# A change to a kernel

A Trainium2 kernel in Tile. Each change is traced through the code before it is run; then its result is given, and at the end why.

## The inputs

From the reference program:

~~~python
D_MODEL = 1024
BATCH = 1
SEQ = 256
DEPTH = 1
GRID_W = 64
CTX_LEN = 256
HEAD_DIM = 64
ROPE_THETA = 10000.0
NORM_EPS = 1e-6
Q_BLOCK = 128
DIFF_HEADS = 4
DIFF_V_DIM = 2 * HEAD_DIM
DIFF_WIDTH = DIFF_HEADS * DIFF_V_DIM
GQA_Q_HEADS = 8
GQA_KV_HEADS = 2
GQA_GROUP = GQA_Q_HEADS // GQA_KV_HEADS
GQA_WIDTH = GQA_Q_HEADS * HEAD_DIM
MIX_WIDTH = DIFF_WIDTH + GQA_WIDTH
GQA_KV_WIDTH = GQA_KV_HEADS * HEAD_DIM
IN_COLS = 3 * DIFF_WIDTH + GQA_WIDTH + 2 * GQA_KV_WIDTH
_IN_SPLITS = (DIFF_WIDTH, 2 * DIFF_WIDTH, 3 * DIFF_WIDTH,
              3 * DIFF_WIDTH + GQA_WIDTH, 3 * DIFF_WIDTH + GQA_WIDTH + GQA_KV_WIDTH)
PEER_HEADS = 8
PEER_N_KEYS = 128
PEER_N_EXPERTS = PEER_N_KEYS * PEER_N_KEYS
PEER_QUERY_DIM = 256
PEER_HALF = PEER_QUERY_DIM // 2
PEER_TOPK = 16
PEER_CHUNK = 128
DEPTH_2 = 2
MIX_WIDTH_2 = D_MODEL
FOURIER_WIDTH = MIX_WIDTH_2 // 2
N_HEADS = (MIX_WIDTH_2 - FOURIER_WIDTH) // HEAD_DIM
N_KV_HEADS = 2
KV_GROUP = N_HEADS // N_KV_HEADS
BLOCK = 128
def setup_inputs(seed=0):
    out = dict(first_inputs(seed))
    for name, value in second_inputs(seed + 1).items():
        if name != "x":
            out[name + "_2"] = value
    return out
def setup_inputs(seed=0):
    import zlib
    import numpy as np
    out = dict(_drawn_inputs(seed))
    spreads = {}
    factors = {'norm1_g': 8.0,
     'norm2_g': 8.0,
     'diff_lq1': 8.0,
     'diff_lq2': 3.224,
     'diff_subln_g': 7.713,
     'gqa_q_norm_g': 8.0,
     'gqa_k_norm_g': 8.0,
     'peer_wq': 3.511,
     'peer_subkeys': 3.488,
     'peer_u': 3.946,
     'peer_v': 3.521,
     'norm1_2': 3.694,
     'b_fourier_2': 3.774,
     'q_norm_2': 8.0,
     'k_norm_2': 8.0,
     'sink_2': 8.0,
     'g_fourier_out_2': 6.167,
     'g_attn_out_2': 5.327,
     'norm2_2': 5.524,
     'conv_b_2': 5.462}
    for name, (base, spread) in spreads.items():
        noise = np.random.default_rng([zlib.crc32(name.encode()), seed]).standard_normal(out[name].shape)
        drawn = base * np.exp(spread * noise) if base else spread * noise
        out[name] = __import__('jax').numpy.asarray(drawn.astype(out[name].dtype))
    for name, factor in factors.items():
        out[name] = (out[name] * factor).astype(out[name].dtype)
    return out
~~~

## The kernel

This version passes the check below. Parts that the changes do not touch are left out, as marked.

~~~python
import math
from contextlib import ExitStack
import concourse.bass as bass
import concourse.tile as tile
from concourse import mybir
from concourse._compat import with_exitstack
F32 = mybir.dt.float32
F32R = mybir.dt.float32r
BF16 = mybir.dt.bfloat16
U32 = mybir.dt.uint32
AF = mybir.ActivationFunctionType
OP = mybir.AluOpType
AX = mybir.AxisListType
PSUM = bass.MemoryType.PSUM
D = 1024
T = 256
NL = 2
NFT = 22
EPS = 1e-6
PRIO = 100
NEG = -3.0e38
# ... lines 22 to 29 stand in the diff
ROWS = {}
_o = 0
for _n, _w in (("gqn", 64), ("gkn", 64), ("lq1", 64), ("lk1", 64), ("lq2", 64), ("lk2", 64),
               ("qn2", 128), ("kn2", 128), ("sink", 16)):
    ROWS[_n] = (_o, _w)
    _o += _w
NROWS = _o
CONST = {}
_o = 0
for _n, _w in (("ident", 128), ("iota", 128), ("rope_a_c", 128), ("rope_a_s", 128), ("rope_b_c", 128),
               ("rope_b_s", 128), ("mask", 256)):
# ... lines 41 to 48 stand in the diff
    nc = tc.nc
    dbg = dbg or {}
    ve, sc, te, gp, sy = nc.vector, nc.scalar, nc.tensor, nc.gpsimd, nc.sync
    cp = ctx.enter_context(tc.tile_pool(name="cp", bufs=1))
    sm = ctx.enter_context(tc.tile_pool(name="sm", bufs=4))
    dp = ctx.enter_context(tc.tile_pool(name="dp", bufs=1, space=bass.MemoryType.DRAM))
    RW = "tile"
    pacc = ctx.enter_context(tc.tile_pool(name="pacc", bufs=4, space=PSUM))
    pps = ctx.enter_context(tc.tile_pool(name="pps", bufs=4, space=PSUM))
    def dump(name, ap):
        if name in dbg:
            sy.dma_start(dbg[name], ap)
# ... lines 61 to 68 stand in the diff
    def con(n):
        o, w = CONST[n]
        return cst[:, o:o + w]
    ident = con("ident")
    halfneg = cp.tile([128, 16], F32, name="halfneg")
    ve.memset(halfneg, -0.5)
    junk = cp.tile([128, 512], BF16, name="junk")
    cur = {}
    def streams(pool, nraw, nsplit):
        cur["pool"], cur["raw"], cur["split"] = pool, nraw, nsplit
    def load_raw(src, shape=None, tag="raw", bufs=None, q=None):
        raw = cur["pool"].tile([128, 1024], F32, name="raw", tag=tag, bufs=bufs or cur["raw"])
        dst = raw if shape is None else raw.rearrange("p (a b) -> p a b", a=shape)
        (q or sy).dma_start(dst, src)
        return raw
    def split(raw):
        hi = cur["pool"].tile([128, 1024], F32R, name="whi", bufs=cur["split"])
        lo = cur["pool"].tile([128, 1024], F32R, name="wlo", bufs=cur["split"])
        with tc.high_priority(PRIO):
            sc.activation(hi, raw, AF.Copy)
            ve.tensor_tensor(lo, raw, hi.bitcast(F32), op=OP.subtract)
        return hi, lo
    def load_w(src, shape=None):
        return split(load_raw(src, shape))
    def mm3(ps, whi, wlo, mhi, mlo, start, stop):
        te.matmul(ps, whi, mhi, start=start, stop=False)
        te.matmul(ps, whi, mlo, start=False, stop=False)
        te.matmul(ps, wlo, mhi, start=False, stop=stop)
    def rows_acc(accs, kts, weights, shi, slo, tail=2):
        last = len(kts) - 1
        def part(i, wt, t):
            hi, lo = wt
            for n in range(2):
                mm3(accs[t, n], shi(kts[i], t), slo(kts[i], t), hi[:, n * 512:(n + 1) * 512],
                    lo[:, n * 512:(n + 1) * 512], i == 0, i == last)
# ... lines 104 to 111 left out
    def new_accs():
        return {(t, n): pacc.tile([128, 512], F32, name="acc") for t in range(2) for n in range(2)}
    def rstd_of(ss, n, width):
        ms = sm.tile([128, 16], F32, name="ms")
        r = sm.tile([128, 16], F32, name="rs")
        ve.tensor_scalar(ms[:, :n], ss, 1.0 / width, EPS, op0=OP.mult, op1=OP.add)
        gp.tensor_tensor(r[:, :n], ms[:, :n], halfneg[:, :n], op=OP.pow)
        return r[:, :n]
    def chunk_sq(ss4, x3, t, n):
        sc.activation(junk, x3[:, t, n * 512:(n + 1) * 512], AF.Square, scale=1.0 / 32.0,
# ... lines 122 to 135 left out
    def transpose_split(pool, src, nb, dhi, dlo, scale, shift=None, diag=None):
        for b0 in range(0, nb, 2):
            ps = pps.tile([128, 2, T], F32, name="ps")
# ... lines 139 to 170 left out
    def norm_T(xn, x3, r, dhi, dlo, pool, scale, shift=None):
        scale_rows(xn, x3, r, 0, D)
        transpose_split(pool, lambda t, b: xn[:, t, b * 128:(b + 1) * 128], 8, dhi, dlo, scale, shift)
    def rope(pool, dst, src, tabc, tabs, H, a, half):
        s4 = src.rearrange("p (h a z i) -> p h a z i", h=H, a=a, z=2)
        t2 = pool.tile([128, 512], F32, name="rt2", bufs=1)[:, :H * 64]
        t1 = pool.tile([128, 512], F32, name="rt1", bufs=1)[:, :H * 64]
        t24 = t2.rearrange("p (h a z i) -> p h a z i", h=H, a=a, z=2)
        tb = tabs.rearrange("p (a z i) -> p a z i", a=a, z=2)
        ve.tensor_tensor(t1.rearrange("p (h d) -> p h d", h=H), src.rearrange("p (h d) -> p h d", h=H),
                         tabc.unsqueeze(1).to_broadcast([128, H, 64]), op=OP.mult)
        for z in range(2):
            for ai in range(a):
                ve.tensor_tensor(t24[:, :, ai, z, :], s4[:, :, ai, 1 - z, :],
                                 tb[:, ai, z, :].unsqueeze(1).to_broadcast([128, H, half]), op=OP.mult)
        t13 = t1.rearrange("p (h d) -> p h d", h=H)
        t23 = t2.rearrange("p (h d) -> p h d", h=H)
        ve.tensor_tensor(dst, t13, t23, op=OP.add)
    def gain_tab(pool, gain, tc_, ts_, a, half, name):
        c = pool.tile([128, 2, 64], F32, name=name + "c")
        s = pool.tile([128, 2, 64], F32, name=name + "s")
        ve.tensor_tensor(c, tc_.rearrange("p (t d) -> p t d", t=2), gain.unsqueeze(1).to_broadcast([128, 2, 64]), op=OP.mult)
        for ai in range(a):
            for z in range(2):
                o = (ai * 2 + z) * half
                g = (ai * 2 + 1 - z) * half
                ve.tensor_tensor(s[:, :, o:o + half], ts_.rearrange("p (t d) -> p t d", t=2)[:, :, o:o + half],
                                 gain[:, g:g + half].unsqueeze(1).to_broadcast([128, 2, half]), op=OP.mult)
        return c, s
    def head_rstd(pool, src, H):
        sq = pool.tile([128, 512], F32, name="sq", bufs=1)[:, :H * 64]
        sc.activation(sq, src, AF.Square)
        hs = sm.tile([128, 16], F32, name="hs")
        ve.tensor_reduce(hs[:, :H], sq.rearrange("p (h d) -> p h d", h=H), axis=AX.X, op=OP.add)
        return rstd_of(hs[:, :H], H, 64)
    def scale_heads(dst, src, r, H):
        ve.tensor_tensor(dst, src, r.unsqueeze(2).to_broadcast([128, H, 64]), op=OP.mult)
    def bcast_cols(dst, colap):
        for hh in range(2):
            ps = pps.tile([128, 4, 128], F32, name="ps")
            for b in range(4):
                te.matmul(ps[:, b, :], colap(hh * 4 + b).to_broadcast([128, 128]), ident, start=True, stop=True)
            sc.activation(dst[:, hh * 512:(hh + 1) * 512], ps, AF.Copy)
    modT = cp.tile([128, 48, 2], F32, name="modT")
    a2 = cp.tile([128, 8], F32, name="a2")
    p2s = ExitStack()
    p2 = p2s.enter_context(tc.tile_pool(name="p2", bufs=1, side="right", reuse_waits=RW))
    x1s = ExitStack()
    x_sb = x1s.enter_context(tc.tile_pool(name="x1p", bufs=1, side="right", reuse_waits=RW)).tile([128, 2, D], F32, name="x_sb")
    with ExitStack() as b1:
        streams(b1.enter_context(tc.tile_pool(name="st1", bufs=1)), 3, 2)
        p1 = b1.enter_context(tc.tile_pool(name="p1", bufs=1))
        p1w = b1.enter_context(tc.tile_pool(name="p1w", bufs=2))
        sT = p1.tile([128, 8, 32], F32, name="sT")
        gp.memset(sT, 0.0)
        sc.activation(sT[:, :, 0:2], col("cc", 0, 16).rearrange("p (k r) -> p k r", r=2), AF.Silu)
        mraw = {}
        def mod_load(n, pool, bufs, q):
            mraw[n] = []
            for j in range(4):
                raw = pool.tile([128, 2, 512], F32, name="mraw", bufs=bufs)
                q.dma_start(raw, w_mod[j * 256:(j + 1) * 256, n * 512:(n + 1) * 512].rearrange("(k p) f -> p k f", p=128))
                mraw[n].append(raw)
        def mod_mm(n):
            ps = pacc.tile([128, 512], F32, name="acc")
            for kt in range(8):
                g = kt % 4
                te.matmul(ps[32 * g:32 * g + 32, :], sT[:, kt, :], mraw[n][kt // 2][:, kt % 2, :],
                          start=(kt < 4), stop=(kt >= 4))
            del mraw[n]
            mr = p1w.tile([128, 512], F32, name="mr", bufs=1)
            sc.activation(mr, ps, AF.Copy)
            ps2 = pps.tile([128, 4, 4, 32], F32, name="ps")
            for b in range(4):
                te.transpose(ps2[:, b], mr[:, b * 128:(b + 1) * 128], ident)
            m2 = sm.tile([128, 4, 2], F32, name="m2")
            ve.tensor_reduce(m2, ps2[:, :, :, 0:2].rearrange("p b g r -> p b r g"), axis=AX.X, op=OP.add)
# ... lines 248 to 267 stand in the diff
                for t in range(2):
                    for n in range(2):
                        chunk_sq(ss4, src, t, n)
                dg = diags(rstd_halves(ss4), 2)
                for b0 in range(0, 8, 2):
                    ps = pps.tile([128, 2, T], F32, name="ps")
                    for b in range(2):
                        for t in range(2):
# ... lines 276 to 295 stand in the diff
        lsum = p1.tile([128, 2], F32, name="lsum")
        lam = p1.tile([128, 1], F32, name="lam")
        for i, (a, b) in enumerate((("lq1", "lk1"), ("lq2", "lk2"))):
            ve.tensor_tensor(lw, row(a), row(b), op=OP.mult)
            ve.tensor_reduce(lsum[:, i:i + 1], lw, axis=AX.X, op=OP.add)
        sc.activation(lsum, lsum, AF.Exp)
        ve.tensor_scalar(lam, lsum[:, 0:1], lsum[:, 1:2], 0.8 - 0.6 * math.exp(0.0), op0=OP.subtract, op1=OP.add)
        gqc, gqs = gain_tab(p1, row("gqn"), con("rope_a_c"), con("rope_a_s"), 2, 16, "gq")
        gkc, gks = gain_tab(p1, row("gkn"), con("rope_a_c"), con("rope_a_s"), 2, 16, "gk")
        rac = con("rope_a_c").rearrange("p (t d) -> p t d", t=2)
        ras = con("rope_a_s").rearrange("p (t d) -> p t d", t=2)
        qz = p1b.tile([128, 4, 2, T], F32, name="qz")
        kT = p1b.tile([128, 4, 2 * T], F32, name="kT")
        gqz = p1b.tile([128, 4, 2, T], F32, name="gqz")
        gkT = p1b.tile([128, 2 * T], F32, name="gkT")
        vv = p1b.tile([128, 4, 512], F32, name="vv")
        gv = p1b.tile([128, 4, 128], F32, name="gv")
# ... lines 313 to 341 stand in the diff
            q = p1w.tile([128, 8, 64], F32, name="prot")
            rope(p1w, q, raw, rac[:, t, :], ras[:, t, :], 8, 2, 16)
            ps = pps.tile([128, 4, 128], F32, name="ps")
            qf = q.rearrange("p h d -> p (h d)")
            for h in range(4):
# ... lines 347 to 367 stand in the diff
            sc.activation(vv[:, key_slot(t), :], accs[t], AF.Copy)
        mod_next(8)
        accs = project(1536, 512, (0, 1))
        for t in range(2):
            raw = p1w.tile([128, 512], F32, name="praw")
            sc.activation(raw, accs[t], AF.Copy)
            r = head_rstd(p1w, raw, 8)
# ... lines 375 to 384 stand in the diff
            ve.tensor_scalar(gqz[0:64, :, 0, t * 128:(t + 1) * 128], ps[0:64], 0.125, None, op0=OP.mult)
            sc.activation(gqz[64:128, :, 1, t * 128:(t + 1) * 128], ps[64:128], AF.Copy, scale=0.125)
        mod_next(9)
        accs = project(2048, 256, (0, 1, 2, 3))
        psk = pps.tile([128, 4, 128], F32, name="ps")
        for t in range(4):
            raw = p1w.tile([128, 128], F32, name="pkraw")
            sc.activation(raw, accs[t][:, 0:128], AF.Copy)
            ve.tensor_copy(gv[:, key_slot(t), :], accs[t][:, 128:256])
            r = head_rstd(p1w, raw, 2)
            k1 = p1w.tile([128, 2, 64], F32, name="pk1")
            if t < 2:
                rope(p1w, k1, raw, gkc[:, t, :], gks[:, t, :], 2, 2, 16)
            else:
                ve.tensor_tensor(k1, raw.rearrange("p (h d) -> p h d", h=2),
                                 row("gkn").unsqueeze(1).to_broadcast([128, 2, 64]), op=OP.mult)
            k2 = p1w.tile([128, 2, 64], F32, name="pk2")
            scale_heads(k2, k1, r, 2)
            te.transpose(psk[:, key_slot(t), :], k2.rearrange("p h d -> p (h d)"), ident)
        sc.activation(gkT, psk.rearrange("p a b -> p (a b)"), AF.Copy)
        mod_next(10)
        dump("qz", qz)
        dump("kT", kT)
# ... lines 408 to 410 left out
        o_cat = p2.tile([128, 2, D], F32, name="o_cat", tag="h2hi")
        pa = b1.enter_context(tc.tile_pool(name="pa", bufs=2))
        def softmax_p(lhsT, rhs, name):
            ps = pps.tile([128, 512], F32, name="ps")
            te.matmul(ps, lhsT, rhs, start=True, stop=True)
# ... lines 416 to 419 left out
            sc.activation(p, ps, AF.Exp, bias=m, accum_out=s)
# ... lines 421 to 423 left out
        def p_transpose(p, i):
            ps = pacc.tile([128, 4, 128], F32, name="acc")
            for k in range(4):
                te.transpose(ps[:, k, :], p[:, k * 128:(k + 1) * 128], ident)
# ... lines 428 to 433 left out
        for t in range(2):
            od = pacc.tile([128, 4, 128], F32, name="acc")
            for h in range(4):
                pr = [softmax_p(qz[:, h, i, t * 128:(t + 1) * 128], kT[:, h, :], "pp") for i in range(2)]
# ... lines 438 to 446 left out
            of = pa.tile([128, 4, 128], F32, name="of", bufs=1)
# ... lines 448 to 452 left out
            ve.tensor_tensor(o_cat[:, t, 0:512].rearrange("p (h d) -> p h d", h=4), of,
                             r.unsqueeze(2).to_broadcast([128, 4, 128]), op=OP.mult)
        mod_next(11)
        for t in range(2):
            for w in range(2):
                og = pacc.tile([128, 4, 128], F32, name="acc")
                rr = sm.tile([128, 4], F32, name="rr")
                for j in range(4):
# ... lines 461 to 463 left out
                    for k in range(4):
                        te.matmul(og[:, j, :], pt[:, k, :], gv[:, k, :], start=(k == 0), stop=(k == 3))
                ve.tensor_tensor(o_cat[:, t, 512 + w * 256:768 + w * 256].rearrange("p (j d) -> p j d", j=4),
                                 og[:, :, w * 64:(w + 1) * 64], rr.unsqueeze(2).to_broadcast([128, 4, 64]), op=OP.mult)
        dump("o_cat", o_cat)
        ve.scalar_tensor_tensor(a2, modT[:, 32:40, 0], 1.0, col("norm2_g", 0, 8), op0=OP.add, op1=OP.mult)
        s08 = p1.tile([128, 1], F32, name="s08")
        ve.tensor_scalar(s08, col("subln"), 1.0 - (0.8 - 0.6 * math.exp(0.0)), None, op0=OP.mult)
        oh = hhi[:, :, 0:T]
        ol = hlo[:, :, 0:T]
        transpose_split(pa, lambda t, b: o_cat[:, t, b * 128:(b + 1) * 128], 8, hhi, hlo,
# ... lines 475 to 477 left out
        bcast_cols(g1b, lambda b: modT[:, 16 + b, 0:1])
        accs = new_accs()
        rows_acc(accs, list(range(8)), lambda kt: load_w(w_out[kt * 128:(kt + 1) * 128, :]),
                 lambda kt, t: oh[:, kt, t * 128:(t + 1) * 128], lambda kt, t: ol[:, kt, t * 128:(t + 1) * 128])
        for t in range(2):
            for n in range(2):
                tmp = pa.tile([128, 512], F32, name="gtmp")
                ve.tensor_tensor(tmp, accs[t, n], g1b[:, n * 512:(n + 1) * 512], op=OP.mult)
                xs = x_sb[:, t, n * 512:(n + 1) * 512]
                ve.tensor_tensor(xs, xs, tmp, op=OP.add)
                chunk_sq(ss_x, x_sb, t, n)
        dump("x1", x_sb)
    IA = 88
    sy.dma_start(x_dram, x_sb)
    with ExitStack() as b2:
# ... lines 493 to 495 left out
        idx = p2.tile([128, 3, T], F32, name="idx")
        h2hi = p2.tile([128, 8, T], F32R, name="h2hi")
        h2lo = p2.tile([128, 8, T], F32R, name="h2lo")
        with tc.tile_pool(name="nt2", bufs=1, reuse_waits=RW) as nt:
            xn = nt.tile([128, 2, D], F32, name="xn")
            norm_T(xn, x_sb, rstd_halves(ss_x), h2hi, h2lo, nt, lambda b: a2[:, b:b + 1], lambda b: modT[:, 24 + b, 0:1])
        x1s.close()
# ... lines 503 to 509 stand in the diff
        def wstat_first(srcs, mhi, mlo, ps):
            wts = [load_w(a_) for a_ in srcs]
            for k0 in range(0, 8, 2):
                for (hi, lo), o in zip(wts, ps):
                    for k in (k0, k0 + 1):
                        mm3(o, hi[:, k * 128:(k + 1) * 128], lo[:, k * 128:(k + 1) * 128], mhi[:, k, :], mlo[:, k, :], k == 0, k == 7)
        qps = {}
        for g in range(3):
            qps[g] = pacc.tile([128, T], F32, name="acc")
        wstat_first([wq[g] for g in range(3)], h2hi, h2lo, [qps[g] for g in range(3)])
# ... lines 520 to 526 stand in the diff
        iota16 = con("iota")[:, 0:16]
        def routing():
            for t in range(2):
                s = pr.tile([128, 16, 128], F32, name="s")
                for g in range(4):
                    ps = pps.tile([128, 4, 128], F32, name="ps")
                    for k in range(4):
                        te.matmul(ps[:, k, :], qp[:, 4 * g + k, t * 128:(t + 1) * 128], skT[:, 4 * g + k, :], start=True, stop=True)
# ... lines 535 to 558 left out
                for h4 in range(2):
                    hs_ = slice(4 * h4, 4 * h4 + 4)
                    ve.tensor_tensor(cand[:, hs_], svv[:, hs_, 0, :].unsqueeze(3).to_broadcast([128, 4, 16, 16]),
                                     svv[:, hs_, 1, :].unsqueeze(2).to_broadcast([128, 4, 16, 16]), op=OP.add)
# ... lines 563 to 581 left out
                ve.tensor_tensor(w, bv, bv[:, :, 0:1].to_broadcast([128, 8, 16]), op=OP.subtract)
# ... lines 583 to 608 left out
                ps = pps.tile([128, 4, 128], F32, name="ps")
                te.transpose(ps[:, 0, :], ij[:, 0, :], ident)
                te.transpose(ps[:, 1, :], ij[:, 1, :], ident)
                te.transpose(ps[:, 2, :], w.rearrange("p h k -> p (h k)"), ident)
# ... lines 613 to 623 left out
        def gbuild():
            iota = con("iota")
            for g in range(T // 4):
                ts = slice(4 * g, 4 * g + 4)
                J = po[0].tile([128, 4, 128], F32, name="J")
                I = po[0].tile([128, 4, 128], F32, name="I")
                ib = iota.unsqueeze(1).to_broadcast([128, 4, 128])
                ve.tensor_tensor(J, ib, idx[:, 1, ts].unsqueeze(2).to_broadcast([128, 4, 128]), op=OP.is_equal)
                ve.tensor_tensor(I, ib, idx[:, 0, ts].unsqueeze(2).to_broadcast([128, 4, 128]), op=OP.is_equal)
                for k in range(4):
                    sc.activation(I[:, k, :], I[:, k, :], AF.Copy, scale=idx[:, 2, 4 * g + k:4 * g + k + 1])
                ps = pps.tile([128, 4, 128], F32, name="ps")
                for k in range(4):
                    te.matmul(ps[:, k, :], J[:, k, :], I[:, k, :], start=True, stop=True)
# ... lines 638 to 655 left out
        ph3 = ExitStack()
        bgen = bg()
        debt = 0.0
        RATE = 2.85
        alive = True
        for p in range(64):
            if 2 * p + 2 > IA and state["A1"] is None:
                while state["A1"] is None:
# ... lines 664 to 670 stand in the diff
                sc.activation(dst, ps, AF.Gelu)
            else:
                sc.activation(ps[:, :, :tau], ps[:, :, :tau], AF.Gelu)
                if tau < T:
                    sc.activation(dst[:, :, tau:], ps[:, :, tau:], AF.Gelu)
                ve.tensor_tensor(dst[:, :, :tau], ps[:, :, :tau], dst[:, :, :tau], op=OP.mult)
            state["icur"] = 2 * p + 2
            debt += RATE
# ... lines 679 to 683 left out
        for _ in bgen:
            pass
# ... lines 686 to 688 left out
        x_sb = ctx.enter_context(tc.tile_pool(name="x2p", bufs=1, side="right", reuse_waits=RW)).tile([128, 2, D], F32, name="x_sb2")
        sy.dma_start(x_sb, x_dram)
        with tc.tile_pool(name="p3", bufs=2, side="right", reuse_waits=RW) as p3:
            fin = p3.tile([128, D], F32, name="fin", bufs=1)
            gp.dma_start(fin, fin_in.partition_broadcast(128))
            gb = p3.tile([128, D], F32, name="g2b", bufs=1)
            bcast_cols(gb, lambda b: modT[:, 40 + b, 0:1])
            accs = new_accs()
            wsp = {}
            def w_split(i):
                p, k = divmod(i, 2)
                if p not in wsp:
# ... lines 701 to 704 left out
                    ve.tensor_tensor(wlo, wt, whi.bitcast(F32), op=OP.subtract)
# ... lines 706 to 708 left out
            rows_acc(accs, list(range(128)), lambda i: load_w(v_in[i * 128:(i + 1) * 128, :]),
# ... lines 710 to 712 left out
            for t in range(2):
                for n in range(2):
# ... lines 715 to 717 left out
                    xs = x_sb[:, t, ns]
                    ve.tensor_tensor(xs, xs, tmp, op=OP.add)
                    chunk_sq(ss_x, x_sb, t, n)
                    ve.tensor_tensor(xs, xs, fin[:, ns], op=OP.mult)
                    chunk_sq(ss_y, x_sb, t, n)
# ... lines 723 to 734 left out
    with ExitStack() as b3:
        pb = b3.enter_context(tc.tile_pool(name="pb", bufs=1, reuse_waits=RW))
        st3 = b3.enter_context(tc.tile_pool(name="st3", bufs=1, reuse_waits=RW))
        streams(st3, 3, 2)
        rows = pb.tile([128, NROWS], F32, name="rows2")
# ... lines 740 to 745 left out
        mhi = pb.tile([128, 4, 512], F32R, name="mhi")
        mlo = pb.tile([128, 4, 512], F32R, name="mlo")
        chi = pb.tile([128, 3, 2, 256], F32R, name="chi")
        clo = pb.tile([128, 3, 2, 256], F32R, name="clo")
        def dft_tables():
            for j in range(2):
                raw = load_raw(dft_in[:, j * 1024:(j + 1) * 1024])
# ... lines 753 to 755 left out
            raw = load_raw(dft_in[:, 2048:3072])
            for z in range(3):
                src = raw[:, min(z, 1) * 512:min(z, 1) * 512 + 512]
# ... lines 759 to 773 left out
        for l in range(NL):
            pat = ExitStack()
            pw = pat.enter_context(tc.tile_pool(name=f"pw{l}", bufs=2, side="right", reuse_waits=RW))
            hhi = pb.tile([128, 8, T], F32R, name="hhi", tag="h3hi")
            hlo = pb.tile([128, 8, T], F32R, name="hlo", tag="h3lo")
# ... lines 779 to 792 left out
            def project2(c0, width):
                kk = 1024 // width
                accs = [pacc.tile([128, 512], F32, name="acc") for t in range(2)]
                for j in range(8 // kk):
                    hi, lo = load_w(wqkv2[l, j * kk * 128:(j + 1) * kk * 128, c0:c0 + width].rearrange("(k p) f -> p k f", p=128), kk)
                    for t in range(2):
                        for k in range(kk):
                            kt = j * kk + k
# ... lines 801 to 806 left out
            psk = pps.tile([128, 4, 128], F32, name="ps")
            for t in range(2):
                raw = pw.tile([128, 128], F32, name="pkraw")
# ... lines 810 to 819 left out
            for t in range(2):
                raw = pw.tile([128, 512], F32, name="praw")
                sc.activation(raw, accs[t], AF.Copy)
                r = head_rstd(pw, raw, 8)
                q = pw.tile([128, 8, 64], F32, name="prot")
                rope(pw, q, raw, qc[:, t, :], qs[:, t, :], 8, 1, 32)
                q2 = pw.tile([128, 4, 2, 64], F32, name="prot2")
                ve.tensor_tensor(q2.rearrange("p j w d -> p w j d"), q.rearrange("p (w j) d -> p w j d", w=2),
                                 r.rearrange("p (w j) -> p w j", w=2).unsqueeze(3).to_broadcast([128, 2, 4, 64]), op=OP.mult)
                ps = pps.tile([128, 4, 128], F32, name="ps")
# ... lines 830 to 836 left out
            def split_ps(ps, h, lw_):
                sc.activation(h, ps, AF.Copy)
                ve.tensor_tensor(lw_, ps, h.bitcast(F32), op=OP.subtract)
            def scores(t):
# ... lines 841 to 844 left out
                for j in range(4):
                    ps = pps.tile([128, 2, T], F32, name="ps")
                    for w in range(2):
                        te.matmul(ps[:, w, :], qz[:, j, w, t * 128:(t + 1) * 128], kT2, start=(w == 0), stop=False)
                    o = (1 - t) * 128
                    te.matmul(ps[:, :, o:o + 128], identr, maskr[:, t].unsqueeze(1).to_broadcast([128, 2, 128]),
# ... lines 851 to 853 left out
                    for w in range(2):
                        sc.activation(p[:, j, w, :], ps[:, w, :], AF.Exp, bias=nm[:, j, w:w + 1], accum_out=s8[:, j, w:w + 1])
                es = sm.tile([128, 4, 2], F32, name="es")
                ve.tensor_tensor(es, jw(snk), nm, op=OP.add)
                sc.activation(es, es, AF.Exp)
                ve.tensor_tensor(s8, s8, es, op=OP.add)
                ve.reciprocal(s8, s8)
                return p, s8
            def values(t, p, s8):
                ogs = [pacc.tile([128, 4, 128], F32, name="acc") for w in range(2)]
                for j in range(4):
                    ps = pps.tile([128, 2, 2, 128], F32, name="ps")
                    for w in range(2):
                        for k in range(2):
                            te.transpose(ps[:, w, k, :], p[:, j, w, k * 128:(k + 1) * 128], ident)
# ... lines 869 to 873 left out
                    for w in range(2):
                        for k in range(2):
                            te.matmul(ogs[w][:, j, :], pt[:, w, k, :], v2[:, k, :], start=(k == 0), stop=(k == 1))
                for w in range(2):
                    ve.tensor_tensor(y_cat[:, t, 512 + w * 256:768 + w * 256].rearrange("p (j d) -> p j d", j=4),
                                     ogs[w][:, :, w * 64:(w + 1) * 64], s8[:, :, w:w + 1].to_broadcast([128, 4, 64]), op=OP.mult)
            def mix_part(z):
# ... lines 881 to 883 left out
                scale_rows(y_cat, y_cat, rstd_of(ss, 2, 512), z * 512, 512)
                gain = col("gao" if z else "gfo", l * 4, 4)
                transpose_split(pw, lambda t, b: y_cat[:, t, (4 * z + b) * 128:(4 * z + b + 1) * 128], 4,
                                hmhi[:, 4 * z:4 * z + 4, :], hmlo[:, 4 * z:4 * z + 4, :],
                                lambda b: gain[:, b:b + 1])
            uhi = pb.tile([128, 4, T], F32R, name="uhi", tag="ufhi")
            ulo = pb.tile([128, 4, T], F32R, name="ulo", tag="uflo")
# ... lines 891 to 897 stand in the diff
            pr0 = scores(0)
            rhi = pb.tile([128, 2, 640], F32R, name="rhi")
            rlo = pb.tile([128, 2, 640], F32R, name="rlo")
            for s in range(2):
                ps = pacc.tile([128, 512], F32, name="acc")
                for k in range(4):
                    mm3(ps, uhi[:, k, s * 128:(s + 1) * 128], ulo[:, k, s * 128:(s + 1) * 128], mhi[:, k, :], mlo[:, k, :], k == 0, k == 3)
                rf = pw.tile([128, 640], F32, name="rf")
# ... lines 906 to 910 left out
                ve.tensor_tensor(rlo[:, s, :], rf, rhi[:, s, :].bitcast(F32), op=OP.subtract)
# ... lines 912 to 916 left out
            for g in range(2):
                ps = pacc.tile([128, 2, T], F32, name="acc")
                for k in range(2):
                    first = True
                    for (o, z) in plan[2 * g + k]:
                        for s in range(2):
                            last = (o, z) == plan[2 * g + k][1] and s == 1
                            mm3(ps[:, k, :], rhi[:, s, o:o + 128], rlo[:, s, o:o + 128], chi[:, z, s, :], clo[:, z, s, :], first, last)
# ... lines 925 to 930 left out
            accs = [pacc.tile([128, 512], F32, name="acc") for t in range(2)]
            for j in range(2):
                hi, lo = load_w(wf2[l, j * 256:(j + 1) * 256, :].rearrange("(k p) f -> p k f", p=128), 2)
                for t in range(2):
                    for k in range(2):
                        b = 2 * j + k
                        mm3(accs[t], fhi[:, b, t * 128:(t + 1) * 128], flo[:, b, t * 128:(t + 1) * 128],
                            hi[:, k * 512:(k + 1) * 512], lo[:, k * 512:(k + 1) * 512], b == 0, b == 3)
            for t in range(2):
                ve.tensor_tensor(y_cat[:, t, 0:512], accs[t], bfb[:, l * 512:(l + 1) * 512], op=OP.add)
            mix_part(0)
            dump(f"ycat{l}", y_cat)
            def add_x(accs):
                ss = new_ss()
                for t in range(2):
                    for n in range(2):
                        xs = x_sb[:, t, n * 512:(n + 1) * 512]
                        ve.tensor_tensor(xs, accs[t, n], xs, op=OP.add)
                        chunk_sq(ss, x_sb, t, n)
                return ss
            accs = new_accs()
            rows_acc(accs, [4, 5, 6, 7, 0, 1, 2, 3], lambda kt: load_w(wo2[l, kt * 128:(kt + 1) * 128, :]),
# ... lines 953 to 955 left out
            hhi = pb.tile([128, 8, T], F32R, name="hhi", tag="h3hi")
            hlo = pb.tile([128, 8, T], F32R, name="hlo", tag="h3lo")
# ... lines 958 to 960 left out
            accs = {(t, n): pacc.tile([128, 512], F32, name="acc") for t in range(2) for n in range(2)}
# ... lines 962 to 975 left out
            with tc.manual_schedule():
# ... lines 977 to 980 left out
                ups = {n: pps.tile([128, T], F32, name="ps") for n in range(3)}
                for k0 in range(0, 8, 2):
                    for n in range(3):
                        hi, lo = wts[n]
# ... lines 985 to 987 left out
                for n, (z, f) in enumerate(seq):
# ... lines 989 to 998 left out
                    hi, lo = wts.pop(n)
# ... lines 1000 to 1006 left out
                    ps = ups.pop(n) if n in ups else pps.tile([128, T], F32, name="ps")
# ... lines 1008 to 1011 left out
                    cw = [col("conv_w", (l * 44 + ft) * 3 + i) for i in range(3)]
                    sc.activation(y, ps, AF.Identity, bias=col("conv_b", l * 44 + ft), scale=cw[1])
                    ve.scalar_tensor_tensor(y[:, 1:T], ps[:, 0:T - 1], cw[0], y[:, 1:T], op0=OP.mult, op1=OP.add)
                    ve.scalar_tensor_tensor(y[:, 0:T - 1], ps[:, 1:T], cw[2], y[:, 0:T - 1], op0=OP.mult, op1=OP.add)
# ... lines 1016 to 1024 left out
            dump(f"xb{l}", x_sb)
    sy.dma_start(out.rearrange("(t p) d -> p t d", p=128), x_sb)
def _tables():
    import numpy as np
    c = np.zeros((128, NCONST), np.float32)
    def put(n, a):
        o, w = CONST[n]
        c[:, o:o + w] = a.reshape(128, w)
    put("ident", np.eye(128, dtype=np.float32))
    put("iota", np.broadcast_to(np.arange(128, dtype=np.float32), (128, 128)))
    def rope_tab(angs):
        cc, ss = [], []
        for a in angs:
            cc += [np.cos(a), np.cos(a)]
            ss += [-np.sin(a), np.sin(a)]
        f = lambda z: np.concatenate(z, 1).astype(np.float32).reshape(2, 128, 64).transpose(1, 0, 2)
        return f(cc), f(ss)
    t = np.arange(256)
    fr = (np.float32(10000.0) ** (-np.arange(16, dtype=np.float32) / np.float32(16))).astype(np.float32)
    ang = lambda p, f: (p.astype(np.float32)[:, None] * f[None, :]).astype(np.float32).astype(np.float64)
# ... lines 1045 to 1047 left out
    inv = (np.float32(1.0) / (np.float32(10000.0) ** (np.arange(0, 64, 2, dtype=np.float32) / np.float32(64)))).astype(np.float32)
# ... lines 1049 to 1051 left out
    ok = np.abs(t[:, None] - t[None, :]) <= 128
    far = np.where(ok, 0.0, MASK).astype(np.float32)
    put("mask", np.concatenate([far[:128, 128:], far[128:, :128]], 1))
    w = np.arange(512)
    m = np.zeros((512, 512))
    m[:, :257] = np.cos(2 * np.pi * np.outer(w, np.arange(257)) / 512)
    m[:, 257:] = np.sin(2 * np.pi * np.outer(w, np.arange(1, 256)) / 512)
    m /= math.sqrt(256 * 512)
    th = 2 * np.pi * np.outer(t, t) / 256
    lay = lambda z, n: z.reshape(n, 128, -1).transpose(1, 0, 2).reshape(128, -1)
    dft = np.concatenate([lay(m, 4), lay(np.cos(th), 2), lay(np.sin(th), 2)], 1).astype(np.float32)
    return c, dft
def pack(inputs):
    import numpy as np
    g = {k: np.asarray(v) for k, v in inputs.items()}
# ... lines 1067 to 1077 stand in the diff
    stat = lambda a, n: a.reshape(8, 128, n, 128).transpose(2, 1, 0, 3).reshape(n, 128, 1024)
    w2 = g["w_in_2"]
    perm = np.concatenate([np.arange(257), np.arange(511, 256, -1)])
    arrs = dict(
        x=g["x"][0], ctx=g["ctx"][0], cols=cols, rows=rows, fin=g["final_norm_g"],
        bf=g["b_fourier_2"].reshape(-1), const=const, dft=dft, w_mod=g["w_mod"][0], w_in=g["w_in"][0],
        w_out=g["w_out"][0], wq=stat(g["peer_wq"][0], 16),
        skT=g["peer_subkeys"][0].reshape(16, 128, 128).transpose(2, 0, 1),
        u=g["peer_u"][0].reshape(128, 128, 8, 128).transpose(0, 3, 2, 1).reshape(128, 128, 1024),
        v=g["peer_v"][0],
        wu2=np.stack([stat(w2[l, :, :512], 4) for l in range(NL)]), wqkv2=w2[:, :, 512:], wf2=g["w_fourier_2"][:, perm, :],
        wo2=g["w_o_2"], wup2=np.stack([stat(g["w_up_2"][l], 44) for l in range(NL)]), wdn2=g["w_down_2"])
    return {k: f(v) for k, v in arrs.items()}
def kernel(**inputs):
# ... lines 1092 to 1104 left out
    return r.results[0]["out_0_dram"].reshape(1, T, D)
~~~

## The check

Each version is built for the chip and then run in the instruction-level simulator with its race detector on. The run must end, and the outputs must be finite and agree with the reference within bounds. A version can fail by a data race, a semaphore race, a deadlock, NaN or inf, wrong values, a read of memory that it has not written, or a refusal by the build. The simulator fills memory that was never written with NaN and refuses most reads of bytes that still belong to an earlier tile. Tile gives a tile its slot at its first write; tiles of one tag take their slots in the order in which the code first writes them, while other ready work may be reordered; a deadlock over slots is found when the kernel is built.

## Change 1, to the kernel above

~~~diff
--- before.py
+++ after.py
@@ -22,8 +22,8 @@
 MASK = -(2.0 ** 127)
 COLS = {}
 _o = 0
-for _n, _w in (("norm1_g", 8), ("norm2_g", 8), ("bmod", 48), ("subln", 1), ("norm1_2", 16), ("norm2_2", 16),
-               ("gfo", 8), ("gao", 8), ("conv_w", NL * 44 * 3), ("conv_b", NL * 44), ("cc", 16)):
+for _n, _w in (("cc", 16), ("norm1_g", 8), ("bmod", 48), ("norm2_g", 8), ("subln", 1), ("norm1_2", 16), ("norm2_2", 16),
+               ("gfo", 8), ("gao", 8), ("conv_w", NL * 44 * 3), ("conv_b", NL * 44)):
     COLS[_n] = (_o, _w)
     _o += _w
 NCOLS = _o
@@ -41,8 +41,6 @@
     CONST[_n] = (_o, _w)
     _o += _w
 NCONST = _o
-class K:
-    pass
 @with_exitstack
 def tile_kernel(ctx: ExitStack, tc: tile.TileContext, x_in, ctx_in, cols_in, rows_in, fin_in, bf_in, const_in,
                 dft_in, w_mod, w_in, w_out, wq, skT_in, u_in, v_in, wu2, wqkv2, wf2, wo2, wup2, wdn2, out, dbg=None):
@@ -61,8 +59,8 @@
     cols = cp.tile([128, NCOLS], F32, name="cols")
     cst = cp.tile([128, NCONST], F32, name="cst")
     x_dram = dp.tile([128, 2, D], F32, name="x_dram")
-    sy.dma_start(cols, cols_in)
-    sy.dma_start(cst, const_in)
+    sy.dma_start(cols[:, 0:72], cols_in[:, 0:72])
+    sy.dma_start(cst[:, 0:128], const_in[:, 0:128])
     def col(n, i=0, w=1):
         o, _ = COLS[n]
         return cols[:, o + i:o + i + w]
@@ -248,20 +246,48 @@
             ve.tensor_tensor(modT[:, n * 4:(n + 1) * 4, :], m2,
                              col("bmod", n * 4, 4).unsqueeze(2).to_broadcast([128, 4, 2]), op=OP.add)
         rows = p1.tile([128, NROWS], F32, name="rows")
-        gp.dma_start(rows, rows_in.partition_broadcast(128))
         def row(n):
             o, w = ROWS[n]
             return rows[:, o:o + w]
         hhi = p1.tile([128, 8, 2 * T], F32R, name="hhi")
         hlo = p1.tile([128, 8, 2 * T], F32R, name="hlo")
         acol = p1.tile([128, 8, 2], F32, name="acol")
+        def project_part(accs, c0, width, js, between=None):
+            kk = 1024 // width
+            for j in js:
+                hi, lo = load_w(w_in[j * kk * 128:(j + 1) * kk * 128, c0:c0 + width].rearrange("(k p) f -> p k f", p=128), kk)
+                for t in accs:
+                    for k in range(kk):
+                        kt = j * kk + k
+                        mm3(accs[t][:, :width], hhi[:, kt, t * 128:(t + 1) * 128], hlo[:, kt, t * 128:(t + 1) * 128],
+                            hi[:, k * width:(k + 1) * width], lo[:, k * width:(k + 1) * width], kt == 0, kt == 7)
+        def project(c0, width, tiles, mod=None):
+            accs = {t: pacc.tile([128, 512], F32, name="acc") for t in tiles}
+            n = width // 128
+            project_part(accs, c0, width, range(n // 2))
+            if mod is not None:
+                mod_next(mod)
+            project_part(accs, c0, width, range(n // 2, n))
+            return accs
+        def modulate(b0):
+            ve.scalar_tensor_tensor(acol[:, b0:b0 + 4, :], modT[:, 8 + b0:12 + b0, :], 1.0,
+                                    col("norm1_g", b0, 4).unsqueeze(2).to_broadcast([128, 4, 2]), op0=OP.add, op1=OP.mult)
+            for r in range(2):
+                for b in range(b0, b0 + 4):
+                    z = xT[:, b, r * T:(r + 1) * T]
+                    h = hhi[:, b, r * T:(r + 1) * T]
+                    if b % 2 == 0:
+                        ve.tensor_scalar(z, z, acol[:, b, r:r + 1], modT[:, b, r:r + 1], op0=OP.mult, op1=OP.add)
+                    else:
+                        sc.activation(z, z, AF.Identity, scale=acol[:, b, r:r + 1], bias=modT[:, b, r:r + 1])
+                    sc.activation(h, z, AF.Copy)
+                    ve.tensor_tensor(hlo[:, b, r * T:(r + 1) * T], z, h.bitcast(F32), op=OP.subtract)
         with tc.tile_pool(name="nt", bufs=1, reuse_waits=RW) as nt:
             c_sb = p2.tile([128, 2, D], F32, name="c_sb", tag="h2hi")
+            sy.dma_start(x_sb, x_in.rearrange("(t p) d -> p t d", p=128))
+            mod_load(2, nt, 8, sy)
             mod_load(0, nt, 8, sy)
-            sy.dma_start(x_sb, x_in.rearrange("(t p) d -> p t d", p=128))
-            mod_load(1, nt, 8, sy)
             sy.dma_start(c_sb, ctx_in.rearrange("(t p) d -> p t d", p=128))
-            mod_mm(0)
             xT = nt.tile([128, 8, 2 * T], F32, name="xT")
             for r, src in ((0, x_sb), (1, c_sb)):
                 ss4 = new_ss()
@@ -276,20 +302,21 @@
                             te.matmul(ps[:, b, t * 128:(t + 1) * 128], src[:, t, (b0 + b) * 128:(b0 + b + 1) * 128],
                                       dg[:, t, :], start=True, stop=True)
                     sc.activation(xT[:, b0:b0 + 2, r * T:(r + 1) * T], ps, AF.Copy)
-                mod_load(2 + r, nt, 8, sy)
-                mod_mm(1 + r)
+                if r == 0:
+                    mod_mm(2)
+                    mod_mm(0)
+            modulate(0)
+            dk = {t: pacc.tile([128, 512], F32, name="acc") for t in range(4)}
+            project_part(dk, 512, 512, (0, 1))
+            mod_load(3, nt, 8, sy)
+            mod_load(1, nt, 8, sy)
             mod_mm(3)
-            ve.scalar_tensor_tensor(acol, modT[:, 8:16, :], 1.0,
-                                    col("norm1_g", 0, 8).unsqueeze(2).to_broadcast([128, 8, 2]), op0=OP.add, op1=OP.mult)
-            for b in range(8):
-                for r in range(2):
-                    z = xT[:, b, r * T:(r + 1) * T]
-                    if b < 2 or r == 0:
-                        ve.tensor_scalar(z, z, acol[:, b, r:r + 1], modT[:, b, r:r + 1], op0=OP.mult, op1=OP.add)
-                    else:
-                        sc.activation(z, z, AF.Identity, scale=acol[:, b, r:r + 1], bias=modT[:, b, r:r + 1])
-                sc.activation(hhi[:, b, :], xT[:, b, :], AF.Copy)
-                ve.tensor_tensor(hlo[:, b, :], xT[:, b, :], hhi[:, b, :].bitcast(F32), op=OP.subtract)
+            mod_mm(1)
+            modulate(4)
+            sy.dma_start(rows, rows_in.partition_broadcast(128))
+            sy.dma_start(cst[:, 128:], const_in[:, 128:])
+            sy.dma_start(cols[:, 72:], cols_in[:, 72:])
+            project_part(dk, 512, 512, (2, 3))
         dump("hhi", hhi.bitcast(F32))
         p1b = b1.enter_context(tc.tile_pool(name="p1b", bufs=1, reuse_waits=RW))
         lw = p1.tile([128, 64], F32, name="lw")
@@ -313,29 +340,30 @@
         for z in (qz, gqz):
             gp.memset(z[0:64, :, 1, :], 0.0)
             gp.memset(z[64:128, :, 0, :], 0.0)
-        def project(c0, width, tiles, mod=None):
-            kk = 1024 // width
-            accs = {t: pacc.tile([128, 512], F32, name="acc") for t in tiles}
-            for j in range(8 // kk):
-                if mod is not None and j == 2:
-                    mod_next(mod)
-                hi, lo = load_w(w_in[j * kk * 128:(j + 1) * kk * 128, c0:c0 + width].rearrange("(k p) f -> p k f", p=128), kk)
-                for t in tiles:
-                    for k in range(kk):
-                        kt = j * kk + k
-                        mm3(accs[t][:, :width], hhi[:, kt, t * 128:(t + 1) * 128], hlo[:, kt, t * 128:(t + 1) * 128],
-                            hi[:, k * width:(k + 1) * width], lo[:, k * width:(k + 1) * width], kt == 0, kt == 7)
-            return accs
         def key_slot(t):
             return t + 2 if t < 2 else t - 2
         st1 = cur["pool"]
-        mod_load(4, st1, 4, gp)
+        mod_load(4, st1, 4, sy)
         def mod_next(n):
             mod_mm(n)
             if n < 11:
                 mod_load(n + 1, st1, 4, gp)
-        accs = project(0, 512, (0, 1))
         mod_next(4)
+        for t in range(4):
+            raw = p1w.tile([128, 512], F32, name="praw")
+            sc.activation(raw, dk[t], AF.Copy)
+            if t < 2:
+                q = p1w.tile([128, 8, 64], F32, name="prot")
+                rope(p1w, q, raw, rac[:, t, :], ras[:, t, :], 8, 2, 16)
+                qf = q.rearrange("p h d -> p (h d)")
+            else:
+                qf = raw
+            ps = pps.tile([128, 4, 128], F32, name="ps")
+            for h in range(4):
+                te.transpose(ps[:, h, :], qf[:, h * 128:(h + 1) * 128], ident)
+            ks = key_slot(t)
+            sc.activation(kT[:, :, ks * 128:(ks + 1) * 128], ps, AF.Copy)
+        accs = project(0, 512, (0, 1), 5)
         for t in range(2):
             raw = p1w.tile([128, 512], F32, name="praw")
             sc.activation(raw, accs[t], AF.Copy)
@@ -347,21 +375,6 @@
                 te.transpose(ps[:, h, :], qf[:, h * 128:(h + 1) * 128], ident)
             ve.tensor_scalar(qz[0:64, :, 0, t * 128:(t + 1) * 128], ps[0:64], 0.125, None, op0=OP.mult)
             sc.activation(qz[64:128, :, 1, t * 128:(t + 1) * 128], ps[64:128], AF.Copy, scale=0.125)
-        accs = project(512, 512, (0, 1, 2, 3), 5)
-        for t in range(4):
-            raw = p1w.tile([128, 512], F32, name="praw")
-            sc.activation(raw, accs[t], AF.Copy)
-            if t < 2:
-                q = p1w.tile([128, 8, 64], F32, name="prot")
-                rope(p1w, q, raw, rac[:, t, :], ras[:, t, :], 8, 2, 16)
-                qf = q.rearrange("p h d -> p (h d)")
-            else:
-                qf = raw
-            ps = pps.tile([128, 4, 128], F32, name="ps")
-            for h in range(4):
-                te.transpose(ps[:, h, :], qf[:, h * 128:(h + 1) * 128], ident)
-            ks = key_slot(t)
-            sc.activation(kT[:, :, ks * 128:(ks + 1) * 128], ps, AF.Copy)
         mod_next(6)
         accs = project(1024, 512, (0, 1, 2, 3), 7)
         for t in range(4):
@@ -375,10 +388,8 @@
             q = p1w.tile([128, 8, 64], F32, name="prot")
             rope(p1w, q, raw, gqc[:, t, :], gqs[:, t, :], 8, 2, 16)
             q2 = p1w.tile([128, 4, 2, 64], F32, name="prot2")
-            scale_heads(q2.rearrange("p j w d -> p w j d"), q.rearrange("p (w j) d -> p w j d", w=2),
-                        r.rearrange("p (w j) -> p w j", w=2).unsqueeze(3).to_broadcast([128, 2, 4, 64]), 8) if False else \
-                ve.tensor_tensor(q2.rearrange("p j w d -> p w j d"), q.rearrange("p (w j) d -> p w j d", w=2),
-                                 r.rearrange("p (w j) -> p w j", w=2).unsqueeze(3).to_broadcast([128, 2, 4, 64]), op=OP.mult)
+            ve.tensor_tensor(q2.rearrange("p j w d -> p w j d"), q.rearrange("p (w j) d -> p w j d", w=2),
+                             r.rearrange("p (w j) -> p w j", w=2).unsqueeze(3).to_broadcast([128, 2, 4, 64]), op=OP.mult)
             ps = pps.tile([128, 4, 128], F32, name="ps")
             for j in range(4):
                 te.transpose(ps[:, j, :], q2[:, j].rearrange("p w d -> p (w d)"), ident)
@@ -503,7 +514,7 @@
         rt = ExitStack()
         pr = rt.enter_context(tc.tile_pool(name="pr", bufs=1, reuse_waits=RW))
         qp = pr.tile([128, 16, T], F32, name="qp")
-        def wstat(src, nb, mhi, mlo, ps):
+        def wstat(src, mhi, mlo, ps):
             hi, lo = load_w(src)
             for k in range(8):
                 mm3(ps, hi[:, k * 128:(k + 1) * 128], lo[:, k * 128:(k + 1) * 128], mhi[:, k, :], mlo[:, k, :], k == 0, k == 7)
@@ -520,7 +531,7 @@
         for g in range(16):
             if g >= 3:
                 qps[g] = pacc.tile([128, T], F32, name="acc")
-                wstat(wq[g], 8, h2hi, h2lo, qps[g])
+                wstat(wq[g], h2hi, h2lo, qps[g])
             sc.activation(qp[:, g, :], qps[g], AF.Copy)
         skT = pr.tile([128, 16, 128], F32, name="skT")
         sy.dma_start(skT, skT_in)
@@ -664,7 +675,7 @@
                     next(bgen)
             ps = pacc.tile([128, 2, T], F32, name="acc")
             for k in range(2):
-                wstat(u_in[2 * p + k], 8, h2hi, h2lo, ps[:, k, :])
+                wstat(u_in[2 * p + k], h2hi, h2lo, ps[:, k, :])
             tau = state["tau"]
             (dst, _, _), = Asl(2 * p, 2 * p + 2, 0, T)
             if tau == 0:
@@ -891,7 +902,7 @@
             for g in range(2):
                 ps = pacc.tile([128, 2, T], F32, name="acc")
                 for k in range(2):
-                    wstat(wu2[l, 2 * g + k], 8, hhi, hlo, ps[:, k, :])
+                    wstat(wu2[l, 2 * g + k], hhi, hlo, ps[:, k, :])
                 split_ps(ps, uhi[:, 2 * g:2 * g + 2, :], ulo[:, 2 * g:2 * g + 2, :])
             if l == 0:
                 dft_tables()
@@ -1067,11 +1078,11 @@
     f = np.ascontiguousarray
     colz = lambda a: a.reshape(-1, 128).T
     cols = np.concatenate([
-        colz(g["norm1_g"]), colz(g["norm2_g"]), colz(g["b_mod"]), colz(g["diff_subln_g"]), colz(g["norm1_2"]),
+        np.stack([g["c"].reshape(8, 128), g["c_ctx"].reshape(8, 128)], -1).transpose(1, 0, 2).reshape(128, -1),
+        colz(g["norm1_g"]), colz(g["b_mod"]), colz(g["norm2_g"]), colz(g["diff_subln_g"]), colz(g["norm1_2"]),
         colz(g["norm2_2"]), colz(g["g_fourier_out_2"]), colz(g["g_attn_out_2"]),
         g["conv_w_2"].reshape(NL, 3, 44, 128).transpose(3, 0, 2, 1).reshape(128, -1),
-        g["conv_b_2"].reshape(NL, 44, 128).transpose(2, 0, 1).reshape(128, -1),
-        np.stack([g["c"].reshape(8, 128), g["c_ctx"].reshape(8, 128)], -1).transpose(1, 0, 2).reshape(128, -1)], 1)
+        g["conv_b_2"].reshape(NL, 44, 128).transpose(2, 0, 1).reshape(128, -1)], 1)
     rows = np.concatenate([g[n].reshape(-1) for n in (
         "gqa_q_norm_g", "gqa_k_norm_g", "diff_lq1", "diff_lk1", "diff_lq2", "diff_lk2", "q_norm_2", "k_norm_2", "sink_2")])
     const, dft = _tables()
~~~

### Trace

1. The hunks, in order.
   - `COLS`: `cc` moves first and `norm2_g` moves behind `bmod`. `class K` goes.
   - `cols` and `cst` are first loaded in part: columns 0:72 and 0:128.
   - The `rows` DMA on `gp` is removed here. `project_part`, `project` and `modulate` are defined.
   - Inside `nt`: mod loads in order 2, 0, then 3, 1 (tag `mraw`, 8 slots); `mod_mm` in order 2, 0, 3, 1; `dk`, four `acc` tiles of `pacc`; hhi/hlo written in halves of four blocks; late loads of `rows`, `cst[:, 128:]`, `cols[:, 72:]`.
   - After `nt`: the old `project` goes, `mod_load(4)` moves to `sy`, kT is built from `dk`, and the mod 5 step moves to the q projection. The old k projection goes.
   - The `if False` arm goes. `wstat` loses `nb` at its definition and three printed callers. `pack` reorders `cols`.

2. Column table. Offsets are cc 0..15, norm1_g 16..23, bmod 24..71, norm2_g 72..79, subln 80. The packed array is c/c_ctx stacked, norm1_g, b_mod, norm2_g, subln, norm1_2, norm2_2, gfo, gao, conv_w, conv_b, in the order of `COLS`. The first DMA brings 72 = 16 + 8 + 48 columns, exactly what `Silu`, `mod_mm` and `modulate` read. `col("norm2_g", 0, 8)` and `col("subln")` are read after `sy.dma_start(cols[:, 72:], ...)` in the code. Closed.

3. Constants and rows. `ident` is `cst[:, 0:128]`, and before the second load the printed lines use only `ident`. `gain_tab` and `rac`, `ras` come after the load of `cst[:, 128:]`. `row("lq1")` comes after the `rows` load. `partition_broadcast` moves from `gp` to `sy`; it is a plain copy with no cast, accumulate or index, and the Trainium skill (DMA: Bandwidth & Descriptors) gives cast, accumulate and indirect transfers to the GpSimd path. Closed.

4. Values of `modulate`. For b0 = 0 it reads `modT[:, 8:12, :]`, produced by `mod_mm(2)`, and `modT[:, b, r]` for b = 0..3, produced by `mod_mm(0)`. For b0 = 4 it reads `modT[:, 12:16, :]` from `mod_mm(3)` and `modT[:, 4..7]` from `mod_mm(1)`. Shapes are [128,4,2] for all three operands of `scalar_tensor_tensor`. Each z is [128,256], and h and the hlo slice match it. Legal and numerically the same as before.

5. Slots of `mraw` in `nt`. Loads 2 and 0 fill 8 slots of 4 KiB. Loads 3 and 1 need them back; `mod_mm(2)` and `mod_mm(0)` are the readers and come earlier. Does either wait on anything late? Each takes one `acc` slot and its result is copied out by `sc.activation(mr, ps, AF.Copy)`. With no other `acc` tile live, these pass. `nt` still holds 8 `mraw` slots plus `xT`, so no space is added there.

6. Slots of `acc`. `pacc` has `bufs=4`, and every use is `pacc.tile([128, 512], F32, name="acc")` or another shape of one bank. [128,512] F32 is 2 KiB per partition, one bank. With `pps` also at 4, the 8 banks of PSUM are all taken, so `acc` has exactly four slots; separate groups of four for `mod_mm` and for the projections would not fit.

7. First writes of `dk`. `dk` has t = 0..3. `project_part(dk, 512, 512, (0, 1))` has kk = 2.
   - j = 0: for t = 0, k = 0, kt = 0, `mm3(accs[t][:, :width], ...)` with start true; then t = 1, 2, 3 the same. All four `dk` tiles now hold a slot.
   - j = 1: kt = 2, 3 accumulate, still in the same banks.
   The inputs are hhi/hlo blocks 0..3, written by `modulate(0)`. The group is open: stop comes only at kt = 7.

8. The next `acc` tile is in `mod_mm(3)`: `ps = pacc.tile([128, 512], F32, name="acc")`, first written by `te.matmul(ps[32 * g:32 * g + 32, :], sT[:, kt, :], ...)`. It is the fifth live tile on four slots. Can a `dk` tile be released first? Its accessors are the matmuls of kt 0..7 and `sc.activation(raw, dk[t], AF.Copy)` after the `nt` block. So a slot returns only after kt = 4..7 have run.

9. What do kt = 4..7 need? `project_part(dk, 512, 512, (2, 3))` reads `hhi[:, kt, ...]` and `hlo[:, kt, ...]` for kt 4..7. Their only writer before it is `modulate(4)`. That reads `acol[:, 4:8]`, computed from `modT[:, 12:16, :]`, whose writer is the `tensor_tensor` at the end of `mod_mm(3)`. That reads `m2`, from `ps2`, from `mr`, from the `acc` tile of `mod_mm(3)`.
   The circle is: `mod_mm(3)` slot ← release of `dk[t]` ← matmuls kt 4..7 ← hhi block 4 ← `modT[:, 12:16]` ← `mod_mm(3)`.

10. Does the old code refute this count? It called `project(512, 512, (0, 1, 2, 3), 5)`, which also ran `mod_mm(5)` with four accumulators live, and that version passes. There the matmuls of j = 2, 3 read hhi/hlo blocks that had been complete since the `nt` block and depend in no way on mod 5. They are ready work and may go ahead of the stalled first write of `mod_mm(5)`; then the copy of an accumulator frees a slot. Only allocation order was at stake. The same holds after the change for `project(1024, 512, (0, 1, 2, 3), 7)`. In the `dk` case the later matmuls depend on the data of the stalled call, so reordering gives no way out.

11. Could the order of first writes let `mod_mm(3)` in ahead of `dk`? Tiles of one tag are first written in code order; all four `dk` tiles are written at j = 0, before `mod_mm(3)`. Even had it gone ahead of one of them, `mod_mm(1)` would still have to fit, but code order rules this out. The hold is therefore the same on every schedule.

12. The remaining places. `project` splits at n // 2: width 512 gives j 0..1 then 2..3, width 256 gives j 0 then 1, matching 8 // kk. `mod_next` is assigned before the first call of `project`. `mod_next(4)` follows `mod_load(4, st1, 4, sy)`, and the loads then go 5, 6, 7 in turn. `mod_next(4)` now stands before the copies of `dk`, again a fifth `acc` tile, but those copies do not read mod 4. The kT code is unchanged apart from `dk`. The `if False` arm never ran. `wstat` callers drop the same argument as the definition. Whether an omitted line uses `K` is not visible; nothing printed does.

13. Weighing. The table reorder, the partial loads and the halved modulation hold up. The one fault is the circle of step 9: four `acc` banks held by half-done `dk` sums, while the modulation that would finish them needs a fifth. It does not depend on timing, and no wrong value, race or unwritten read is found ahead of it. Slots are worked out while the kernel is built, so the forecast is a deadlock found at build time, at the first matmul of `mod_mm(3)`.

Verdict before the run: it deadlocks (chance of passing: 3 in 100).

### Result

The version deadlocked.

~~~text
DeadlockException: Deadlock detected!
Tile acc_340 (needed by I-341, InstMatmult from kernel.py::236) is waiting for a slot of tag 'acc' (without tag= or offset=, a tile's tag is its name) of pool 'pacc' (bufs=4); all of that tag's slots are held by acc_260, acc_261, acc_262, acc_263.
Tile mraw_530 (needed by I-531, InstDMACopy from kernel.py::230) is waiting for a slot of tag 'mraw' (without tag= or offset=, a tile's tag is its name) of pool 'st1' (bufs=4); all of that tag's slots are held by mraw_503, mraw_505, mraw_507, mraw_509.
Tile whi_592 (needed by I-594, InstActivation from kernel.py::86) is waiting for a slot of tag 'whi' (without tag= or offset=, a tile's tag is its name) of pool 'st1' (bufs=2); all of that tag's slots are held by whi_408, whi_438.
Tile raw_671 (needed by I-672, InstDMACopy from kernel.py::80) is waiting for a slot of tag 'raw' (without tag= or offset=, a tile's tag is its name) of pool 'st1' (bufs=3); all of that tag's slots are held by raw_590, raw_608, raw_653.
If the tiles on a line above must be live at the same time, raise bufs= for their tag or give some of them another tag.
  line 1113, in kernel: with _tile.TileContext(nc) as tc:
~~~

## Trying a fix

Steps 8 and 9 found this. `acc_340`, wanted by I-341 at line 236, is the accumulator of `mod_mm(3)`; `acc_260` to `acc_263` are the four `dk` tiles on `bufs=4`. The `mraw`, `whi` and `raw` lines queue behind it. `mod_mm` needs a bank outside `acc`.

~~~diff
--- before.py
+++ after.py
@@ -231,5 +231,5 @@
                 mraw[n].append(raw)
         def mod_mm(n):
-            ps = pacc.tile([128, 512], F32, name="acc")
+            ps = pps.tile([128, 512], F32, name="ps")
             for kt in range(8):
                 g = kt % 4
~~~

Both `mod_mm(3)` and `mod_mm(1)` now take `ps` slots, so `dk` may keep all four `acc` banks. Each call holds its sum and `ps2` together, two of four `ps` slots, and no printed `ps` tile stays half-done across a call. PSUM stays at eight banks. The shared tag adds waits in code order, but none on later work. The main risk is a second fault in the early projection, such as an SBUF slot or space conflict. Chance of passing: 88 in 100.

The patched version passed the check.

The run confirms that the circle is gone and that no second fault hid behind it; the patched version was not run on a chip. The patch cures the fault and keeps the whole change. It gives up a little of the `ps` rotation: every `mod_mm` call now takes two tiles of that tag, one after the other. The try said that a call holds its sum and `ps2` together, which is not so: `ps2` is first written from `mr`, after the copy into `mr` that is the last use of the sum. The same line also covers `mod_next(4)`, where `dk` is still uncopied; no run tested that place alone.

## Why change 1 failed

The rule that decides the case: a tile takes its slot at its first write, in code order within a tag, and the slot comes back only after the tile's last use. A circle that closes through data cannot be opened by reordering.

Before the change, `mod_mm(0)` to `mod_mm(3)` and the whole modulation stood ahead of the first projection, so no open sum held a slot of `pacc` that they needed.

On a chip. The build stops while the instructions are being ordered, so no program exists and nothing reaches a chip.

The trace in hindsight. The forecast was right, and steps 8 and 9 decided it.

One phrase claims too much. Step 4 says "numerically the same as before", but for b = 1, r = 0 the affine moves from `ve.tensor_scalar` to `sc.activation`, so the last bits may differ. The patched version keeps these lines and passes.

Step 10's account of why the old fifth tile was harmless rests on scheduling freedom and was not tested by itself. The columns, constants and `rows` of steps 2 and 3 stand in the patched version, which passes as a whole. The doubt left open in step 12, a use of `K` in left-out lines, is settled by it as well: the removal is harmless.

To carry over. When a change keeps accumulators open across a computation that feeds their own later matmuls, count the slots of that tag, and check that the computation needs no more slots of it than the open accumulators leave free.
